# A change to a kernel

A Trainium2 kernel in raw Bass. Each change is traced through the code before it is run; then its result is given, and at the end why.

## The inputs

From the reference program:

~~~python
D_MODEL = 1024
BATCH = 1
SEQ = 256
DEPTH = 1
DEC_BATCH = 8
DEC_SEQ = 8
PAST_LEN = 2048
PAGE_SIZE = 128
MIX_WIDTH = D_MODEL
RET_WIDTH = MIX_WIDTH // 2
RET_HEADS = 4
RET_HEAD_DIM = RET_WIDTH // RET_HEADS
MLSTM_WIDTH = MIX_WIDTH - RET_WIDTH
MLSTM_HEADS = 4
MLSTM_HEAD_DIM = MLSTM_WIDTH // MLSTM_HEADS
CONV_WIDTH = 4
CHUNK = 128
ROPE_BASE = 10000.0
N_EXPERTS = 32
TOP_K = 4
D_FF = D_MODEL
SWIGLU_LIMIT = 7.0
SWIGLU_ALPHA = 1.702
EXPERT_BLOCK = 128
N_MOD = 6
EPS = 1e-6
PROJ_SIZES = (RET_WIDTH, RET_WIDTH, RET_WIDTH, RET_WIDTH, 2 * MLSTM_WIDTH, MLSTM_WIDTH, MLSTM_WIDTH, MLSTM_HEADS, MLSTM_HEADS)
PROJ_COLS = sum(PROJ_SIZES)
kernel_name = 'hybrid_retention_mlstm_moe_step'
_drawn_inputs = setup_inputs
def setup_inputs(seed: int = 0) -> dict:
    key = jax.random.key(seed)
    ks = iter(jax.random.split(key, 32))
    f32 = jnp.float32
    def nrm(shape, scale):
        return jax.random.normal(next(ks), shape, f32) * scale
    return {
        'x_prompt': nrm((BATCH, SEQ, D_MODEL), 1.0),
        'x_sample': nrm((DEC_BATCH, DEC_SEQ, D_MODEL), 1.0),
        'c_prompt': nrm((BATCH, D_MODEL), 1.0),
        'c_sample': nrm((DEC_BATCH, D_MODEL), 1.0),
        'state_ret': nrm((DEPTH, DEC_BATCH, RET_HEADS, RET_HEAD_DIM, RET_HEAD_DIM), 0.5),
        'state_mlstm_c': nrm((DEPTH, DEC_BATCH, MLSTM_HEADS, MLSTM_HEAD_DIM, MLSTM_HEAD_DIM), 0.5),
        'state_mlstm_n': nrm((DEPTH, DEC_BATCH, MLSTM_HEADS, MLSTM_HEAD_DIM), 0.5),
        'state_mlstm_m': nrm((DEPTH, DEC_BATCH, MLSTM_HEADS), 1.0),
        'state_conv': nrm((DEPTH, DEC_BATCH, CONV_WIDTH - 1, 2 * MLSTM_WIDTH), 1.0),
        'w_mod': nrm((DEPTH, D_MODEL, N_MOD * D_MODEL), 0.5 * D_MODEL ** -0.5),
        'b_mod': nrm((DEPTH, N_MOD * D_MODEL), 0.02),
        'g_mix': 1.0 + nrm((DEPTH, D_MODEL), 0.02),
        'g_ffn': 1.0 + nrm((DEPTH, D_MODEL), 0.02),
        'w_in': nrm((DEPTH, D_MODEL, PROJ_COLS), D_MODEL ** -0.5),
        'b_igate': nrm((DEPTH, MLSTM_HEADS), 0.1),
        'b_fgate': jnp.linspace(3.0, 6.0, MLSTM_HEADS, dtype=f32)[None, :] + nrm((DEPTH, MLSTM_HEADS), 0.1),
        'w_conv': nrm((DEPTH, CONV_WIDTH, 2 * MLSTM_WIDTH), CONV_WIDTH ** -0.5),
        'b_conv': nrm((DEPTH, 2 * MLSTM_WIDTH), 0.02),
        'g_ret': 1.0 + nrm((DEPTH, RET_HEADS, RET_HEAD_DIM), 0.02),
        'g_mlstm': 1.0 + nrm((DEPTH, MLSTM_HEADS, MLSTM_HEAD_DIM), 0.02),
        'w_out': nrm((DEPTH, MIX_WIDTH, D_MODEL), MIX_WIDTH ** -0.5),
        'w_router': nrm((DEPTH, D_MODEL, N_EXPERTS), D_MODEL ** -0.5),
        'b_router': nrm((DEPTH, N_EXPERTS), 0.01),
        'w_up': nrm((DEPTH, N_EXPERTS, D_MODEL, 2 * D_FF), D_MODEL ** -0.5),
        'b_up': nrm((DEPTH, N_EXPERTS, 2 * D_FF), 0.02),
        'w_down': nrm((DEPTH, N_EXPERTS, D_FF, D_MODEL), D_FF ** -0.5),
        'b_down': nrm((DEPTH, N_EXPERTS, D_MODEL), 0.02),
        'g_final': 1.0 + nrm((D_MODEL,), 0.02),
    }
def setup_inputs(seed=0):
    import zlib
    import numpy as np
    out = dict(_drawn_inputs(seed))
    spreads = {}
    factors = {'g_ffn': 3.414,
     'g_ret': 7.69,
     'g_mlstm': 8.0,
     'b_router': 5.831,
     'b_up': 8.0,
     'b_down': 33.583,
     'g_final': 9.349}
    for name, (base, spread) in spreads.items():
        noise = np.random.default_rng([zlib.crc32(name.encode()), seed]).standard_normal(out[name].shape)
        drawn = base * np.exp(spread * noise) if base else spread * noise
        out[name] = __import__('jax').numpy.asarray(drawn.astype(out[name].dtype))
    for name, factor in factors.items():
        out[name] = (out[name] * factor).astype(out[name].dtype)
    return out
~~~

## The kernel

This version passes the check below. Parts that the changes do not touch are left out, as marked.

~~~python
import numpy as np
import concourse.bass as bass
from concourse import mybir
from contextlib import ExitStack
D = 1024
KD = D // 128
SEQ, NSEQ, TS = 256, 8, 8
NTOK = SEQ + NSEQ * TS
NT = 3
ROWS = [128, 128, 64]
H = 4
HD = 128
NE = 32
# ... lines 14 to 16 left out
PAST = 2048
BIG_BLOCK = 128
SIZES = (32, 64, 128)
ROUNDS = -(-NTOK // BIG_BLOCK)
SLOT = 4096
def log_gamma():
    return np.log1p(-np.exp2(-5.0 - np.arange(H, dtype=np.float32))).astype(np.float32)
def constant_tables():
# ... lines 25 to 43 left out
    pos = np.stack([i, i + 128, PAST + i % TS], 1).astype(f)
# ... lines 45 to 47 left out
    t["sin"] = np.sin(ang).astype(f).reshape(128, NT * 64)
    idx = np.stack([i, i, i % TS], 1).astype(f)
    length = np.array([128, 128, TS], f)
# ... lines 51 to 57 stand in the diff
def gate_selectors():
    s = np.zeros((128, 4, NTOK), np.float32)
    cond = np.concatenate([np.zeros(SEQ, int), 1 + np.arange(NSEQ * TS) // TS])
# ... lines 61 to 63 left out
def build(nc, a):
    F32, BF, I32, U32 = mybir.dt.float32, mybir.dt.bfloat16, mybir.dt.int32, mybir.dt.uint32
    ALU, ACT, AX = mybir.AluOpType, mybir.ActivationFunctionType, mybir.AxisListType
    X = AX.X
    tabs = constant_tables()
# ... lines 69 to 75 stand in the diff
            n = int(np.prod(shape))
            assert off + n <= WORDS, (off, shape)
            v = mem[:, off:off + n]
            if len(shape) == 1:
                return v
            names = "abcd"[:len(shape)]
            return v.rearrange(f"p ({' '.join(names)}) -> p {' '.join(names)}",
                               **{k: s for k, s in zip(names, shape)})
        def at_bf(off, *shape):
            n = int(np.prod(shape))
            v = mem[:, off:off + n // 2].bitcast(BF)
            if len(shape) == 1:
                return v
            names = "abcd"[:len(shape)]
            return v.rearrange(f"p ({' '.join(names)}) -> p {' '.join(names)}",
                               **{k: s for k, s in zip(names, shape)})
# ... lines 92 to 94 left out
        def take(n):
            o = cursor[0]
            cursor[0] += n
            assert cursor[0] <= WORDS, cursor[0]
            return o
# ... lines 100 to 103 left out
        CW = cursor[0] - C0
        def K(name, *shape):
            v = tabs[name]
# ... lines 107 to 113 stand in the diff
        stat = at(take(160), 160)
        gt = {k: at(take(NT * H), NT, H) for k in
              ("ipre", "fpre", "fabs", "b", "g", "M", "mt", "mprev", "wint", "expm", "wk", "btot", "mlast")}
        igf = at(take(16), 16)
        m0all = at(take(32), NSEQ, H)
        m0tok = at(take(4), 4)
        cdec = at(take(64), 2, 32)
        nT = at(take(64), 2, 32)
        wg = at(take(KD * 8), KD, 8)
# ... lines 123 to 129 stand in the diff
        take(33)
        hr = at(take(4), 4)
        mv2 = at(take(8), H, 2)
        top8 = at(take(24), NT, 8)
        idx8 = mem[:, cursor[0]:cursor[0] + 24].bitcast(U32).rearrange("p (t k) -> p t k", t=NT)
        take(24)
        idxf = at(take(24), NT, 8)
        nmax = at(take(4), 4)
        logit = at(take(96), NT, 32)
        pexp = at(take(96), NT, 32)
        ss = at(take(8), 8)
        halves = at(take(4), 4)
        rs = at(take(8), 8)
        B0 = cursor[0]
        o = B0
        hT = at(o, KD, NTOK)
# ... lines 146 to 156 stand in the diff
        acc = yfin; gateA = yfin; o += 3072
        mo = at(o, NT, 512); rg = at(o + 1536, NT, 512); xin = at(o, NT, D)
        h2p = at_bf(o, 3, NT, D); o += 3072
        rq = at(o, NT, 512); crow = at(o, D); o += 1536
        gateF = at(o, NT, D)
        gnorm = at(o, 2, 512)
        xpp = at(o, KD, 3 + SEQ); xps = at(o + KD * (3 + SEQ), KD, NSEQ, 3 + TS)
        o += KD * (3 + SEQ) + KD * NSEQ * (3 + TS)
# ... lines 165 to 177 stand in the diff
        assert o <= WORDS, o
        o = 4 * SLOT
        S0_near = at(o, 2, NSEQ, HD + 1); bmod = at(o, 12, 128); o += 2 * NSEQ * (HD + 1)
# ... lines 181 to 190 left out
        brows = at(4 * SLOT, 3 * D)
# ... lines 192 to 196 left out
        EARLY = 3
        SPLIT = [(0, 0), (1, 0), (0, 1), (2, 0), (1, 1), (0, 2), (2, 1), (1, 2), (2, 2)]
# ... lines 199 to 203 left out
        def S(name):
            if name not in sems:
                sems[name] = ctx.enter_context(nc.semaphore(name))
            return sems[name]
# ... lines 208 to 220 left out
        def flat(bank0, n):
            return psum[:, bank0:bank0 + -(-n // 512), :].rearrange("p b n -> p (b n)")[:, 0:n]
        def chained(eng, name):
            n = [0]
            def step(ins):
                n[0] += 1
                ins.then_inc(S(name), 1)
                eng.wait_ge(S(name), n[0])
# ... lines 229 to 263 left out
        def tok(t):
            return slice(128 * t, 128 * t + ROWS[t])
        block = ctx.enter_context(nc.Block())
        @block.sync
        def _(sp):
# ... lines 269 to 281 left out
            def load_state(i):
                src = a["state_mlstm_c"] if i >= H else a["state_ret"]
# ... lines 284 to 292 left out
            def expert_chunk(e, c):
                if c < 4:
                    src = a["w_up"][0][e, 256 * c:256 * (c + 1), :].rearrange("(j p) n -> p j n", p=128)
                    dst = at(c * SLOT, 2, 2 * D)
                else:
                    src = a["w_down"][0][e, 512 * (c - 4):512 * (c - 3), :].rearrange("(j p) n -> p j n", p=128)
                    dst = at(c * SLOT, 4, D)
# ... lines 300 to 327 left out
        def _(pe):
# ... lines 329 to 331 left out
            def take_chunk(n):
                pe.wait_ge(loaded[n % 4], 16 * (n // 4 + 1))
                return slot8(n % 4)
# ... lines 335 to 355 left out
            def cumulate():
                pe.wait_ge(S("logf_ready"), 1)
                for t in range(NT):
                    n = ROWS[t]
                    tri = K("tri") if t < 2 else K("triS")
# ... lines 361 to 396 left out
            for n in range(4, 20):
# ... lines 398 to 468 left out
                if name == "rv":
                    for h in range(2 * H):
                        src = (rq, rk)[h // H]
# ... lines 472 to 485 left out
            def scores(g):
                kind, t = GROUPS[g]
                n = ROWS[t]
                src = qkT if kind else rT
# ... lines 490 to 496 left out
            for g, (kind, t) in enumerate(GROUPS):
                n = ROWS[t]
                w = HD + kind
                src = qkT if kind else rT
# ... lines 501 to 553 left out
            pe.transpose(psum[0:4, 0, 128:256], Cst[:, 1, :, HD], ident).then_inc(S("n_rows"), 1)
            def turn_mixed(k, i):
                y = (rg, mo)[k // H]
                if i >= 6:
                    pe.wait_ge(S("evac2"), i - 5)
                for t in range(NT):
                    last = pe.transpose(psum[:, i % 6, tok(t)], y[0:ROWS[t], t, 128 * (k % H):128 * (k % H) + 128],
                                        ident[0:ROWS[t], 0:ROWS[t]])
# ... lines 562 to 573 stand in the diff
            pe.wait_ge(S("y_ready"), 5)
            pe.wait_ge(S("combined"), 6)
            pe.wait_ge(S("n_copied"), 1)
# ... lines 577 to 579 left out
            gate_rows(EARLY, 4)
            pe.wait_ge(S("y_ready"), 6)
# ... lines 582 to 642 stand in the diff
                    for k in range(KD):
                        for part in range(3):
# ... lines 645 to 734 left out
                        pe.wait_ge(S("added"), 3 * its + 2)
                    scatter(its, t)
# ... lines 737 to 742 stand in the diff
                expert(0, e, e, count, count_next)
            most = pe.value_load(counts_i[0:1, NE:NE + 1], min_val=0, max_val=NTOK)
# ... lines 745 to 753 left out
        def _(act):
            for dst, src in ((prow[0:4, :], a["w_conv"][0]), (prow[4:5, :], a["b_conv"]),
                             (prow[5:6, :], a["g_mix"]), (prow[6:7, :], a["g_ffn"]),
                             (prow[7:31, :], a["state_conv"][0].rearrange("b j n -> (b j) n"))):
                act.dma_start(dst, src).then_inc(S("params_in"), 16)
# ... lines 759 to 763 left out
            def evac(name, pairs):
# ... lines 765 to 767 left out
                act.copy(*pairs[-1]).then_inc(S("evacuated"), 1)
# ... lines 769 to 772 left out
            for t in range(4):
                src = a["b_mod"][0].rearrange("(n t j) -> t n j", t=4, j=128)[t]
                act.dma_start(bmod[32 * t:32 * t + 32, :, :], src.partition_broadcast(32)).then_inc(S("bmod_in"), 16)
            act.dma_start(wg[:, :, :], a["w_in"][0][:, 4096:4104].rearrange("(k p) n -> p k n", p=128)).then_inc(S("small_in"), 16)
            act.dma_start(igf[:, 0:4], a["b_igate"][0].partition_broadcast(128)).then_inc(S("small_in"), 16)
            act.dma_start(igf[:, 4:8], a["b_fgate"][0].partition_broadcast(128)).then_inc(S("small_in"), 16)
            act.dma_start(wr[:, :, :], a["w_router"][0].rearrange("(k p) n -> p k n", p=128)).then_inc(S("small_in"), 16)
            act.dma_start(brout, a["b_router"][0].partition_broadcast(128)).then_inc(S("small_in"), 16)
            act.dma_start(m0all[:, :, :], a["state_mlstm_m"][0].partition_broadcast(128)).then_inc(S("small_in"), 16)
            for b in range(NSEQ):
                act.dma_start(m0tok[TS * b:TS * b + TS, :], a["state_mlstm_m"][0][b].partition_broadcast(TS)).then_inc(S("small_in"), 16)
            def evac_mod(n):
                evac(f"mod{n}", [(modr[:, n, :], psum[:, bq(f"mod{n}"), 0:128])])
            def evac_modT(n):
                src = psum[:, bq(f"modT{n}"), 0:128].rearrange("p (t c) -> p t c", t=4)[:, :, 0:9]
# ... lines 788 to 819 left out
            for n in range(4, 20):
# ... lines 821 to 829 left out
                else:
                    for t in range(NT):
                        b = bq(f"{name}_{t}")
                        if name == "mv":
                            def dst(n_, c0, c1):
                                return vaug[0:n_, t, c0 // 128:c1 // 128, 0:128]
                        else:
                            def dst(n_, c0, c1):
                                return DST[name][0:n_, t, c0:c1]
                        if t < 2:
                            src = psum[:, b, :]
                            if name == "mv":
                                src = src.rearrange("p (h e) -> p h e", h=4)
                            evac(f"{name}_{t}", [(dst(128, 0, 512), src)])
                        else:
                            pairs = []
                            for u in range(2):
                                src = psum[64 * u:64 * u + 64, b, 0:256]
                                if name == "mv":
                                    src = src.rearrange("p (h e) -> p h e", h=2)
# ... lines 850 to 892 left out
            act.dma_start(a["m_s"][0], gt["mt"][TS - 1:64:TS, 2, :]).then_inc(S("state_out"), 16)
# ... lines 894 to 897 left out
            for i in range(2 * H):
                act.wait_ge(S("carriedS"), i + 1)
                dst = a["c_s"] if i >= H else a["ret_s"]
# ... lines 901 to 904 left out
            act.copy(tmpB[0:4, 1, :], psum[0:4, 0, 128:256]).then_inc(S("n_copied"), 1)
# ... lines 906 to 910 left out
            act.dma_start(sel.rearrange("p u t -> p (u t)"), a["selectors"]).then_inc(S("sel_in"), 16)
            act.dma_start(x2[:, 0:2, :], a["x_prompt"][0].rearrange("(t p) d -> p t d", p=128)).then_inc(S("x2_in"), 16)
            act.dma_start(x2[0:64, 2, :], a["x_sample"].rearrange("b t d -> (b t) d")).then_inc(S("x2_in"), 16)
            def evac2(i, dst, n, cols=512):
                act.wait_ge(S("proj2"), i + 1)
                act.copy(dst, psum[0:n, i % 6, 0:cols]).then_inc(S("evac2"), 1)
# ... lines 917 to 919 left out
            for t in range(NT):
                for u in range(2):
                    evac2(i, gateA[0:ROWS[t], t, 512 * u:512 * u + 512], ROWS[t])
                    i += 1
            act.wait_ge(S("y_ready"), len(GROUPS))
# ... lines 925 to 953 stand in the diff
                last = act.activation(pexp[0:n, t, :], logit[0:n, t, :], ACT.Exp, bias=nmax[0:n, t:t + 1])
            last.then_inc(S("softmax_exp"), 1)
            def copy_gathered(i, count):
                def copy(slots):
                    act.wait_ge(S("gathered"), i + 1)
                    act.copy(xg[:, :, 0:slots], flat(4, D).rearrange("p (k s) -> p k s", k=KD)[:, :, 0:slots])\
                       .then_inc(S("xg_ready"), 1)
                by_size(act, count, copy)
            def expert(r, e, it, count, count_next):
# ... lines 963 to 968 left out
                def turned(slots):
                    n = 8 * slots
                    act.wait_ge(S("act_turned"), it + 1)
                    act.copy(actT.rearrange("p j s -> p (j s)")[:, 0:n], flat(0, n)).then_inc(S("actT_ready"), 1)
# ... lines 973 to 977 left out
                act.copy(G, psum[:, 7, 0:NTOK]).then_inc(S("G_ready"), 1)
                act.wait_ge(used[4], it + 1)
# ... lines 980 to 988 stand in the diff
                expert(0, e, e, count, count_next)
            most = act.value_load(counts_i[0:1, NE:NE + 1], min_val=0, max_val=NTOK)
# ... lines 991 to 998 left out
            for t in range(NT):
                act.wait_ge(S("x3_ready"), t + 1)
                act.wait_ge(S("squares"), 6 + t)
                act.activation(gt_.rearrange("p u n -> p (u n)")[0:ROWS[t], :], x2[0:ROWS[t], t, :], ACT.Square,
                               accum_out=ss[0:ROWS[t], t:t + 1]).then_inc(S("squares"), 1)
            act.wait_ge(S("y_final"), 2)
            act.dma_start(a["y_prompt"][0].rearrange("(t p) d -> p t d", p=128), x2[:, 0:2, :]).then_inc(S("y_out"), 16)
            act.wait_ge(S("y_final"), 3)
            act.dma_start(a["y_sample"].rearrange("b t d -> (b t) d"), x2[0:64, 2, :]).then_inc(S("y_out"), 16)
# ... lines 1008 to 1011 left out
        def _(pool):
# ... lines 1013 to 1024 left out
            def rstd(out, src, scale):
                step(pool.tensor_scalar(out, src, scale, EPS, ALU.mult, ALU.add))
                return pool.tensor_tensor(out, out, halves[0:out.shape[0], 0:out.shape[1]], ALU.pow)
            def mod_bias(n):
                pool.wait_ge(S("evacuated"), Q[f"mod{n}"] + 1)
                pool.tensor_tensor(modr[:, n, :], modr[:, n, :], bmod[:, n, :], ALU.add).then_inc(S("mod_biased"), 1)
# ... lines 1031 to 1068 left out
            def mask_queries(i):
                q = (qkT if i >= H else rT)[:, i % H, SEQ:NTOK].rearrange("p (b t) -> p b t", b=NSEQ)
                pool.tensor_copy(QM[:, i % 2, :, 0:TS], q).then_inc(S("qmask_ready"), 1)
# ... lines 1072 to 1077 left out
            def head_rstd(g):
                pool.wait_ge(S("moments"), g + 1)
                n = ROWS[GROUPS[g][1]]
                rstd(hr[0:n, :], mv2[0:n, :, 1], 1.0).then_inc(S("head_rstd"), 1)
# ... lines 1082 to 1104 left out
            pool.wait_ge(S("y_ready"), len(GROUPS))
            pool.wait_ge(S("state_out"), 16 * STORES)
            pool.wait_ge(S("S0_out"), 16 * 2 * H)
# ... lines 1108 to 1131 stand in the diff
            def pick_bias(e):
                col = bass.ds(e, 1) if not isinstance(e, int) else slice(e, e + 1)
                pool.tensor_copy(bsel, K("biasrow")[:, col].to_broadcast([128, 128])).then_inc(S("bsel_ready"), 1)
# ... lines 1135 to 1137 left out
            pool.wait_ge(S("counts_ready"), 1)
# ... lines 1139 to 1145 left out
            for t in range(NT):
                pool.wait_ge(S("squares"), 7 + t)
                n = ROWS[t]
                rstd(rs[0:n, t:t + 1], ss[0:n, t:t + 1], 1.0 / D).then_inc(S("rstd3"), 1)
        @block.vector
        def _(dve):
            step = chained(dve, "dve_step")
            TT, TSC, STT = dve.tensor_tensor, dve.tensor_scalar, dve.scalar_tensor_tensor
            dve.wait_ge(S("rstd_ready"), 1)
# ... lines 1155 to 1157 left out
            def modulate(src, coef, n0, g_row, sem):
                step(STT(coef, modT[:, n0 + 8:n0 + 16, :], 1.0,
                         parT[:, :, g_row:g_row + 1].to_broadcast([128, KD, 9]), ALU.add, ALU.mult))
                for k in range(KD):
                    TSC(hT[:, k, 0:SEQ], src[:, k, 0:SEQ], coef[:, k, 0:1], modT[:, n0 + k, 0:1], ALU.mult, ALU.add)
                def seqs(v):
                    return v[:, :, SEQ:NTOK].rearrange("p k (b t) -> p k b t", b=NSEQ)
                def cols(v):
                    return v.unsqueeze(3).to_broadcast([128, KD, NSEQ, TS])
                step(TT(seqs(hT), seqs(src), cols(coef[:, :, 1:9]), ALU.mult))
                TT(seqs(hT), seqs(hT), cols(modT[:, n0:n0 + 8, 1:9]), ALU.add).then_inc(S(sem), 1)
# ... lines 1169 to 1374 left out
            for g in range(len(GROUPS)):
# ... lines 1376 to 1381 left out
                    carry(g + 1)
                norm_end(g)
                if samples:
# ... lines 1385 to 1463 stand in the diff
                    dve.wait_ge(S("gathered"), i)
                sl = K("slots")[:, bass.ds(r * 128, 128)] if not isinstance(r, int) else \
                    K("slots")[:, r * 128:r * 128 + 128]
# ... lines 1467 to 1470 left out
            def expert(r, e, it, count):
# ... lines 1472 to 1482 left out
                def swiglu(slots):
# ... lines 1484 to 1488 left out
                    TSC(g_, gate_in, 7.0, None, ALU.min).then_inc(S("gate_ready"), 1)
                    TSC(l_, lin_in, 7.0, -7.0, ALU.min, ALU.max).then_inc(S("lin_clipped"), 1)
                    dve.wait_ge(S("lin_clipped"), it + 1)
                    dve.wait_ge(S("gate_ready"), it + 1)
                    STT(l_, l_, 1.0, g_, ALU.add, ALU.mult).then_inc(S("lin_gated"), 1)
# ... lines 1494 to 1499 left out
            def add_scattered(it):
                for t in range(NT):
                    dve.wait_ge(S("scattered"), 3 * it + t + 1)
                    v = acc[:, t, :] if t < 2 else acc[:, 2, 0:512]
                    src = flat((6, 4, 6)[t], D if t < 2 else 512)
                    TT(v, v, src, ALU.add).then_inc(S("added"), 1)
                dve.wait_ge(S("added"), 3 * it + 4)
            def finish(its):
# ... lines 1508 to 1513 left out
                for t in range(NT):
                    n = ROWS[t]
                    dve.wait_ge(S("scattered"), 3 * its + t + 1)
                    if t < 2:
                        TT(acc[:, t, :], flat(6 - 2 * t, D), gateF[:, t, :], ALU.mult).then_inc(S("added"), 1)
                        dve.wait_ge(S("added"), 3 * its + 2 + t)
                    else:
                        for u in range(2):
                            cols = slice(512 * u, 512 * u + 512)
                            last = TT(acc[0:64, 2, cols], psum[64 * u:64 * u + 64, 6, :], gateF[0:64, 2, cols], ALU.mult)
# ... lines 1524 to 1530 stand in the diff
                step(TT(pexp[0:n, t, :], pexp[0:n, t, :], route[0:n, t, :], ALU.mult))
                step(dve.reduce_sum(nmax[0:n, t:t + 1], pexp[0:n, t, :], X))
                step(dve.reciprocal(nmax[0:n, t:t + 1], nmax[0:n, t:t + 1]))
                step(TSC(gate[0:n, t, 0:NE], pexp[0:n, t, :], nmax[0:n, t:t + 1], None, ALU.mult))
            for part in range(3):
                dve.wait_ge(S(f"part{part}"), NT)
# ... lines 1537 to 1579 left out
~~~

## The check

Each version is built for the chip and then run in the instruction-level simulator with its race detector on. The run must end, and the outputs must be finite and agree with the reference within bounds. A version can fail by a data race, a semaphore race, a deadlock, NaN or inf, wrong values, a read of memory that it has not written, or a refusal by the build. The simulator fills memory that was never written with NaN and refuses most reads of bytes that still belong to an earlier tile.

## Change 1, to the kernel above

~~~diff
--- before.py
+++ after.py
@@ -51,7 +51,7 @@
     t["qdec"] = np.exp(lg * (idx[:, :, None] + 1)).astype(f).reshape(128, NT * H)
     t["kdec"] = (np.exp(lg * (length[None, :, None] - 1 - idx[:, :, None])) * f(SCALE)).astype(f).reshape(128, NT * H)
     t["seqmask"] = ((i[:, None] // TS) == np.arange(NSEQ)[None, :]).astype(f)
-    t["slots"] = np.tile(np.arange(ROUNDS * 128, dtype=f), (128, 1))
+    t["slots"] = np.tile(np.arange(1, ROUNDS * 128 + 1, dtype=f), (128, 1))
     t["biasrow"] = ((i[:, None] % 32 == np.arange(33)[None, :] % NE) & (i[:, None] // 32 != 1)).astype(f)
     t["eidx"] = np.tile(np.arange(32, dtype=f), (128, 1))
     return {k: np.ascontiguousarray(v.astype(f)) for k, v in t.items()}
@@ -69,7 +69,7 @@
     lg = log_gamma()
     ctx = ExitStack()
     with ctx:
-        WORDS = 53110
+        WORDS = 53200
         mem = ctx.enter_context(nc.sbuf_tensor("mem", [128, WORDS], F32))
         psum = ctx.enter_context(nc.psum_tensor("psum", [128, 8, 512], F32))
         def at(off, *shape):
@@ -107,7 +107,9 @@
             return at(const_off[name], *(shape or (v.shape[1],)))
         ident = K("ident")
         ones = K("ones")
-        cT = at(take(KD * 32), KD, 32)
+        cT_off = take(KD * 32)
+        cT = at(cT_off, KD, 32)
+        P = at_bf(cT_off, NT, 128); bsel = at_bf(cT_off + 192, 128)
         parT = at(take(KD * 32), KD, 32)
         coefA = at(take(KD * 9), KD, 9)
         coefF = at(take(KD * 9), KD, 9)
@@ -123,7 +125,9 @@
         wr = at(take(KD * NE), KD, NE)
         pos = at(take(NT * 33), NT, 33)
         gate = at(take(NT * 33), NT, 33)
-        route = at(take(NT * NE), NT, NE)
+        route = at_bf(take(NT * NE // 2), NT, NE)
+        tri_bf = at_bf(take(64), 128)
+        ones_bf = at_bf(take(64), 128)
         brout = at(take(NE), NE)
         counts = at(take(33), 33)
         counts_i = mem[:, cursor[0]:cursor[0] + 33].bitcast(I32)
@@ -146,11 +150,10 @@
         comb = at(o + 1024, H, HD + 1)
         nrm = at(o + 1540, H, 128)
         xg = at(o, KD, 128)
-        Pg = at(o + 1024, NT, 128); G = at(o + 1408, NTOK); P = at_bf(o + 1728, NT, 128)
-        bsel = at_bf(o + 1920, 128)
+        Pg = at(o + 1024, NT, 128); G = at(o + 1408, NTOK)
         o += KD * NTOK
         modr = at(o, 12, 128)
-        bparts = at_bf(o, 3 * D)
+        yd = at(o, 2, 512)
         o += 1536
         modT = at(o, 48, 9); o += 432
         rk = at(o, NT, 512); rv = at(o + 1536, NT, 512); yfin = at(o, NT, D); prow = at(o + 1536, D)
@@ -165,13 +168,13 @@
         o5 = o
         qkT = at(o, KD, NTOK); o += KD * NTOK
         rT = at(o, KD, NTOK); xnT = rT; o += KD * NTOK
-        x2 = at(o5 + 296, NT, D)
-        sel = at(o5 + 3368, 4, NTOK)
-        xnT2 = at(o5 + 4648, KD, NTOK); lgT = at(o5 + 4648, NTOK)
-        gt_ = at(o5 + 3368, 2, 512); sg = at(o5 + 4392, 2, 512); li = at(o5 + 5416, 2, 512)
-        actT = at(o5 + 6440, KD, 128); yd = at(o5 + 7464, 2, 512)
+        x2 = at(o5 + 200, NT, D)
+        sel = at(o5 + 3272, 4, NTOK)
+        lgT = at(o5 + 4552, NTOK)
+        gt_ = at(o5 + 3272, 2, 512); sg = at(o5 + 4296, 2, 512); li = at(o5 + 5320, 2, 512)
+        actT = at(o5 + 6344, KD, 128); bparts = at_bf(o5 + 7368, 3 * D)
         gfin = li
-        assert o5 + 7464 + 1024 <= WORDS, o5 + 8488
+        assert o5 + 7368 + 1536 <= WORDS, o5 + 8904
         vaug = at(o, NT, H, HD + 1); o += NT * H * (HD + 1)
         Wm = at(o, NT, H, 128); o += 1536
         tmpA = at(o, H, 128); o += 512
@@ -562,12 +565,19 @@
                 last.then_inc(S("proj2"), 1)
             def gate_rows(i0, n0):
                 i = i0
+                late = i0 > EARLY
                 for t in range(NT):
                     for n in range(2):
-                        if i >= 6:
+                        if late:
+                            if i >= i0 + 2:
+                                pe.wait_ge(S("evac2"), i - 1)
+                            else:
+                                pe.wait_ge(S("residual"), 5 + i - i0)
+                        elif i >= 6:
                             pe.wait_ge(S("evac2"), i - 5)
+                        b = 6 + i % 2 if late else i % 6
                         for u in range(4):
-                            last = pe.matmul(psum[0:ROWS[t], i % 6, 128 * u:128 * u + 128], sel[:, u, tok(t)],
+                            last = pe.matmul(psum[0:ROWS[t], b, 128 * u:128 * u + 128], sel[:, u, tok(t)],
                                              modr[:, n0 + n, :], start=True, stop=True)
                         last.then_inc(S("proj2"), 1)
                         i += 1
@@ -582,61 +592,82 @@
             for k in range(EARLY, KD):
                 turn_mixed(k, k + 6)
             pe.wait_ge(S("evac2"), KD + 6)
-            for t in range(NT):
-                for u in range(2):
-                    i = 2 * t + u
-                    w = take_chunk(20 + u)
-                    if i >= 2:
-                        pe.wait_ge(S("residual"), i - 1)
-                    for k in range(KD):
-                        if t < 2:
-                            last = pe.matmul(psum[:, 6 + u, :], hT[:, k, tok(t)], w[:, k, :],
-                                             start=(k == 0), stop=(k == KD - 1))
-                            continue
-                        for v in range(2):
-                            last = pe.matmul(psum[64 * v:64 * v + 64, 6 + u, 0:256], hT[:, k, tok(t)],
-                                             w[:, k, 256 * v:256 * v + 256], start=(k == 0), stop=(k == KD - 1))
-                    last.then_inc(S("outproj"), 1)
+            def out_product(t, u):
+                i = 2 * t + u
+                w = take_chunk(20 + u)
+                if i >= 2:
+                    pe.wait_ge(S("residual"), i - 1)
+                for k in range(KD):
+                    if t < 2:
+                        last = pe.matmul(psum[:, 6 + u, :], hT[:, k, tok(t)], w[:, k, :],
+                                         start=(k == 0), stop=(k == KD - 1))
+                        continue
+                    for v in range(2):
+                        last = pe.matmul(psum[64 * v:64 * v + 64, 6 + u, 0:256], hT[:, k, tok(t)],
+                                         w[:, k, 256 * v:256 * v + 256], start=(k == 0), stop=(k == KD - 1))
+                last.then_inc(S("outproj"), 1)
+            def turn_normed(t):
+                n = ROWS[t]
+                pe.wait_ge(S("xn2_ready"), t + 1)
+                if t:
+                    pe.wait_ge(S("h2_ready"), t)
+                for k in range(KD):
+                    last = pe.transpose(flat(0, D)[:, 128 * k:128 * k + n], yfin[0:n, t, 128 * k:128 * k + 128],
+                                        ident[0:n, 0:n])
+                last.then_inc(S("xn2_turned"), 1)
+            def route_tile(t):
+                pe.wait_ge(S("h2_ready"), t + 1)
+                for k in range(KD):
+                    last = pe.matmul(psum[0:32, 4, tok(t)], wr[:, k, :], hT[:, k, tok(t)],
+                                     start=(k == 0), stop=(k == KD - 1))
+                last.then_inc(S("routerT"), 1)
+            def turn_logits(t):
+                n = ROWS[t]
+                pe.wait_ge(S("lgT_ready"), t + 1)
+                pe.transpose(psum[0:n, 5, 32 * t:32 * t + 32], lgT[0:32, tok(t)], ident[0:32, 0:32])\
+                    .then_inc(S("logits"), 1)
+            def turn_rows(t):
+                pe.wait_ge(S("h2_ready"), t + 1)
+                if t:
+                    pe.wait_ge(S("part0"), t)
+                    pe.wait_ge(S("rest0"), t)
+                for k in range(KD):
+                    last = pe.transpose(flat(2, D)[0:ROWS[t], 128 * k:128 * k + 128], hT[:, k, tok(t)], ident)
+                last.then_inc(S("h2_rows"), 1)
+            def place_tile(t):
+                n = ROWS[t]
+                pe.wait_ge(S("route_ready"), t + 1)
+                for s in range(t):
+                    pe.matmul(psum[0:n, 5, 128 + 32 * t:160 + 32 * t], ones_bf[:, 0:n], route[:, s, :],
+                              start=(s == 0), stop=False)
+                pe.matmul(psum[0:n, 5, 128 + 32 * t:160 + 32 * t], tri_bf[0:n, 0:n], route[0:n, t, :],
+                          start=(t == 0), stop=True)
+                pe.matmul(psum[:, 0, 0:32], ones_bf[0:n, :], route[0:n, t, :], start=(t == 0),
+                          stop=(t == NT - 1)).then_inc(S("places"), 1)
+            out_product(0, 0)
+            out_product(0, 1)
+            out_product(1, 0)
+            turn_normed(0)
+            out_product(1, 1)
+            route_tile(0)
+            turn_rows(0)
+            out_product(2, 0)
+            turn_logits(0)
+            out_product(2, 1)
             pe.wait_ge(S("outproj"), 6)
             pe.nop().then_inc(used[0], 1)
             pe.nop().then_inc(used[1], 1)
+            turn_normed(1)
+            route_tile(1)
+            turn_normed(2)
+            turn_rows(1)
+            turn_logits(1)
+            route_tile(2)
+            turn_rows(2)
+            turn_logits(2)
+            for t in range(NT):
+                place_tile(t)
             gate_rows(KD + 6, 10)
-            pe.wait_ge(S("xn2_ready"), 3)
-            i = KD + 12
-            for k in range(KD):
-                pe.wait_ge(S("evac2"), i - 5)
-                for t in range(NT):
-                    last = pe.transpose(psum[:, i % 6, tok(t)], yfin[0:ROWS[t], t, 128 * k:128 * k + 128],
-                                        ident[0:ROWS[t], 0:ROWS[t]])
-                last.then_inc(S("proj2"), 1)
-                i += 1
-            pe.wait_ge(S("h2_ready"), 1)
-            for k in range(KD):
-                last = pe.matmul(psum[0:32, 6, 0:NTOK], wr[:, k, :], hT[:, k, :], start=(k == 0), stop=(k == KD - 1))
-            last.then_inc(S("routerT"), 1)
-            for t in range(NT):
-                pe.wait_ge(S("evac2"), KD * 2 + 12)
-                if t == 2:
-                    pe.wait_ge(S("rest0"), 1)
-                for k in range(KD):
-                    b = 2 * (t % 2) + k // 4
-                    last = pe.transpose(psum[0:ROWS[t], b, 128 * (k % 4):128 * (k % 4) + 128], hT[:, k, tok(t)], ident)
-                last.then_inc(S("h2_rows"), 1)
-            pe.wait_ge(S("lgT_ready"), 1)
-            for t in range(NT):
-                last = pe.transpose(psum[0:ROWS[t], 7, 32 * t:32 * t + 32], lgT[0:32, tok(t)], ident[0:32, 0:32])
-            last.then_inc(S("logits"), 1)
-            pe.wait_ge(S("route_ready"), 1)
-            for t in range(NT):
-                n = ROWS[t]
-                for s in range(t):
-                    pe.matmul(psum[0:n, 6, 32 * t:32 * t + 32], ones[:, 0:n], route[:, s, :], start=(s == 0), stop=False)
-                pe.matmul(psum[0:n, 6, 32 * t:32 * t + 32], K("tri")[0:n, 0:n], route[0:n, t, :],
-                          start=(t == 0), stop=True)
-            for s in range(NT):
-                last = pe.matmul(psum[:, 6, 96:128], ones[0:ROWS[s], :], route[0:ROWS[s], s, :], start=(s == 0),
-                                 stop=(s == NT - 1))
-            last.then_inc(S("places"), 1)
             def gather(i, count):
                 def products(slots):
                     pe.wait_ge(S("P_ready"), i + 1)
@@ -737,6 +768,7 @@
             for part in range(3):
                 pe.wait_ge(S(f"part{part}"), NT)
             gather(0, None)
+            pe.wait_ge(S("counts_ready"), 1)
             with pe.Fori(0, NE) as e:
                 count = pe.value_load(counts_i[0:1, bass.ds(e, 1)], min_val=0, max_val=NTOK)
                 count_next = pe.value_load(counts_i[0:1, bass.ds(e + 1, 1)], min_val=0, max_val=NTOK)
@@ -925,29 +957,44 @@
             for k in range(EARLY, KD):
                 evac2(i, hT[:, k, :], 128, NTOK)
                 i += 1
-            for t in range(NT):
+            def square_tile(t):
                 act.wait_ge(S("residual"), 2 * t + 2)
                 act.wait_ge(S("squares"), 3 + t)
-                act.activation(yd.rearrange("p u n -> p (u n)")[0:ROWS[t], :], x2[0:ROWS[t], t, :], ACT.Square,
+                act.activation(li.rearrange("p u n -> p (u n)")[0:ROWS[t], :], x2[0:ROWS[t], t, :], ACT.Square,
                                accum_out=ss[0:ROWS[t], 3 + t:4 + t]).then_inc(S("squares"), 1)
-            for t in range(NT):
-                for u in range(2):
-                    evac2(i, gateF[0:ROWS[t], t, 512 * u:512 * u + 512], ROWS[t])
-                    i += 1
-            for k in range(KD):
-                evac2(i, xnT2[:, k, :], 128, NTOK)
-                i += 1
-            act.wait_ge(S("routerT"), 1)
-            act.copy(lgT[0:32, :], psum[0:32, 6, 0:NTOK]).then_inc(S("lgT_ready"), 1)
-            for t, part in SPLIT:
+            def copy_logits(t):
+                act.wait_ge(S("routerT"), t + 1)
+                act.copy(lgT[0:32, tok(t)], psum[0:32, 4, tok(t)]).then_inc(S("lgT_ready"), 1)
+            def take_part(t, part):
                 n = ROWS[t]
                 if part == 0:
                     act.wait_ge(S("h2_rows"), t + 1)
-                    src = flat(2 * (t % 2), D)[0:n]
+                    src = flat(2, D)[0:n]
                 else:
                     act.wait_ge(S(f"rest{part - 1}"), t + 1)
                     src = yfin[0:n, t, :]
                 act.copy(h2p[0:n, part, t, :], src).then_inc(S(f"part{part}"), 1)
+            square_tile(0)
+            square_tile(1)
+            copy_logits(0)
+            take_part(0, 0)
+            take_part(0, 1)
+            square_tile(2)
+            take_part(0, 2)
+            copy_logits(1)
+            take_part(1, 0)
+            copy_logits(2)
+            take_part(2, 0)
+            take_part(1, 1)
+            take_part(1, 2)
+            take_part(2, 1)
+            take_part(2, 2)
+            for t in range(NT):
+                for u in range(2):
+                    act.wait_ge(S("proj2"), i + 1)
+                    act.copy(gateF[0:ROWS[t], t, 512 * u:512 * u + 512], psum[0:ROWS[t], 6 + i % 2, :])\
+                        .then_inc(S("evac2"), 1)
+                    i += 1
             act.wait_ge(S("softmax_in"), 1)
             for t in range(NT):
                 n = ROWS[t]
@@ -980,9 +1027,11 @@
                 act.wait_ge(used[5], it + 1)
                 act.copy(yd.rearrange("p u n -> p (u n)"), flat(2, D)).then_inc(S("y_copied"), 1)
             act.wait_ge(S("P_zero"), 1)
+            act.wait_ge(S("yd_zero"), 1)
             act.nop().then_inc(S("G_ready"), 1)
             act.nop().then_inc(S("y_copied"), 1)
             copy_gathered(0, None)
+            act.wait_ge(S("counts_ready"), 1)
             with act.Fori(0, NE) as e:
                 count = act.value_load(counts_i[0:1, bass.ds(e, 1)], min_val=0, max_val=NTOK)
                 count_next = act.value_load(counts_i[0:1, bass.ds(e + 1, 1)], min_val=0, max_val=NTOK)
@@ -1108,24 +1157,27 @@
             for q in range(4):
                 pool.dma_start(brows[32 * q:32 * q + 32, 0:2 * D], a["b_up"][0]).then_inc(S("brows_in"), 16)
                 pool.dma_start(brows[32 * q:32 * q + 32, 2 * D:3 * D], a["b_down"][0]).then_inc(S("brows_in"), 16)
-            pool.wait_ge(S("squares"), 6)
-            rstd(rs[:, 0:3], ss[:, 3:6], 1.0 / D).then_inc(S("rstd_ready"), 1)
-            pool.wait_ge(S("residual"), 6)
-            pool.wait_ge(S("rstd_ready"), 2)
             step(pool.memset(h2p[64:128, :, 2, :], 0.0))
+            pool.memset(P, 0.0)
+            pool.tensor_copy(tri_bf, K("tri"))
+            pool.tensor_copy(ones_bf, ones).then_inc(S("P_zero"), 1)
             pool.wait_ge(S("brows_in"), 16 * 8)
-            pool.wait_ge(S("proj2"), KD + 12)
             step(pool.tensor_copy(bparts, brows))
             step(pool.tensor_tensor(brows[64:128, :], brows[64:128, :], bparts[64:128, :], ALU.subtract))
+            step(pool.tensor_copy(bparts[64:128, :], brows[64:128, :]))
+            for t in range(NT):
+                pool.wait_ge(S("squares"), 4 + t)
+                n = ROWS[t]
+                rstd(rs[0:n, t:t + 1], ss[0:n, 3 + t:4 + t], 1.0 / D).then_inc(S("rstd_ready"), 1)
+                pool.wait_ge(S("rstd_ready"), 2 + t)
+                if t == 0:
+                    step(pool.tensor_tensor(brows[96:128, :], brows[96:128, :], bparts[96:128, :], ALU.subtract))
+                    pool.tensor_copy(bparts[96:128, :], brows[96:128, :]).then_inc(S("bias_split"), 1)
+                    pool.wait_ge(S("bias_split"), 1)
             pool.wait_ge(S("h2_rows"), NT)
             pool.memset(G, 0.0)
-            pool.memset(yd, 0.0)
-            pool.memset(P, 0.0).then_inc(S("P_zero"), 1)
-            pool.wait_ge(S("P_zero"), 1)
-            step(pool.tensor_copy(bparts[64:128, :], brows[64:128, :]))
-            step(pool.tensor_tensor(brows[96:128, :], brows[96:128, :], bparts[96:128, :], ALU.subtract))
-            pool.tensor_copy(bparts[96:128, :], brows[96:128, :]).then_inc(S("bias_split"), 1)
-            pool.wait_ge(S("bias_split"), 1)
+            pool.wait_ge(S("proj2"), KD + 12)
+            pool.memset(yd, 0.0).then_inc(S("yd_zero"), 1)
             def expert(r, e, it):
                 pool.wait_ge(used[4], it + 1)
                 pick_bias(e + 1)
@@ -1385,79 +1437,98 @@
                     carry(g + 1)
                 if more:
                     combine(g + 1)
+            step(STT(coefF, modT[:, 32:40, :], 1.0, parT[:, :, 6:7].to_broadcast([128, KD, 9]), ALU.add, ALU.mult))
+            step(dve.memset(pos, 0.0))
             dve.wait_ge(S("x2_in"), 32)
             dve.wait_ge(S("evac2"), KD + 6)
-            for t in range(NT):
-                n = ROWS[t]
-                for u in range(2):
-                    i = 2 * t + u
-                    dve.wait_ge(S("outproj"), i + 1)
-                    xs = x2[0:n, t, 512 * u:512 * u + 512]
-                    ga = gateA[0:n, t, 512 * u:512 * u + 512]
-                    if t < 2:
-                        step(TT(ga, psum[0:n, 6 + u, :], ga, ALU.mult))
-                    else:
-                        for v in range(2):
-                            gv = ga[:, 256 * v:256 * v + 256]
-                            last = TT(gv, psum[64 * v:64 * v + 64, 6 + u, 0:256], gv, ALU.mult)
-                        step(last)
-                    TT(xs, xs, ga, ALU.add).then_inc(S("residual"), 1)
-            dve.wait_ge(S("rstd_ready"), 2)
-            for t in range(NT):
+            def residual(t, u):
+                n = ROWS[t]
+                dve.wait_ge(S("outproj"), 2 * t + u + 1)
+                xs = x2[0:n, t, 512 * u:512 * u + 512]
+                ga = gateA[0:n, t, 512 * u:512 * u + 512]
+                if t < 2:
+                    step(TT(ga, psum[0:n, 6 + u, :], ga, ALU.mult))
+                else:
+                    for v in range(2):
+                        gv = ga[:, 256 * v:256 * v + 256]
+                        last = TT(gv, psum[64 * v:64 * v + 64, 6 + u, 0:256], gv, ALU.mult)
+                    step(last)
+                TT(xs, xs, ga, ALU.add).then_inc(S("residual"), 1)
+            def normalise(t):
+                dve.wait_ge(S("rstd_ready"), 2 + t)
                 TSC(yfin[0:ROWS[t], t, :], x2[0:ROWS[t], t, :], rs[0:ROWS[t], t:t + 1], None, ALU.mult)\
                     .then_inc(S("xn2_ready"), 1)
-            dve.wait_ge(S("evac2"), 2 * KD + 12)
-            modulate(xnT2, coefF, 24, 6, "h2_ready")
+            def modulate_tile(t):
+                dve.wait_ge(S("xn2_turned"), t + 1)
+                src = flat(0, D).rearrange("p (k s) -> p k s", k=KD)
+                if t < 2:
+                    for k in range(KD):
+                        last = TSC(hT[:, k, tok(t)], src[:, k, :], coefF[:, k, 0:1], modT[:, 24 + k, 0:1],
+                                   ALU.mult, ALU.add)
+                    last.then_inc(S("h2_ready"), 1)
+                    return
+                def seqs(v):
+                    return v.rearrange("p k (b t) -> p k b t", b=NSEQ)
+                def cols(v):
+                    return v.unsqueeze(3).to_broadcast([128, KD, NSEQ, TS])
+                dst = seqs(hT[:, :, SEQ:NTOK])
+                step(TT(dst, seqs(src[:, :, 0:64]), cols(coefF[:, :, 1:9]), ALU.mult))
+                TT(dst, dst, cols(modT[:, 24:32, 1:9]), ALU.add).then_inc(S("h2_ready"), 1)
             def leave_rest(t, part):
                 n = ROWS[t]
                 dve.wait_ge(S(f"part{part}"), t + 1)
                 rest = yfin[0:n, t, :]
-                before = rest if part else flat(2 * (t % 2), D)[0:n]
+                before = rest if part else flat(2, D)[0:n]
                 TT(rest, before, h2p[0:n, part, t, :], ALU.subtract).then_inc(S(f"rest{part}"), 1)
-            leave_rest(0, 0)
-            leave_rest(1, 0)
-            leave_rest(0, 1)
-            dve.wait_ge(S("logits"), 1)
-            for t in range(NT):
-                n = ROWS[t]
-                TT(logit[0:n, t, :], psum[0:n, 7, 32 * t:32 * t + 32], brout[0:n, :], ALU.add)\
-                    .then_inc(S("logits_biased"), 1)
-            leave_rest(2, 0)
-            dve.wait_ge(S("logits_biased"), NT)
-            for t in range(NT):
-                last = dve.max(top8[0:ROWS[t], t, :], logit[0:ROWS[t], t, :])
-            step(last)
-            for t in range(NT):
-                dve.max_index(idx8[0:ROWS[t], t, :], top8[0:ROWS[t], t, :], logit[0:ROWS[t], t, :])
-                last = TSC(nmax[0:ROWS[t], t:t + 1], top8[0:ROWS[t], t, 0:1], -1.0, None, ALU.mult)
-            last.then_inc(S("softmax_in"), 1)
-            dve.wait_ge(S("softmax_in"), 1)
-            for t in range(NT):
-                last = dve.tensor_copy(idxf[0:ROWS[t], t, :], idx8[0:ROWS[t], t, :])
-            step(last)
-            for k in range(4):
-                for t in range(NT):
-                    n = ROWS[t]
+            def choose(t):
+                n = ROWS[t]
+                dve.wait_ge(S("logits"), t + 1)
+                step(TT(logit[0:n, t, :], psum[0:n, 5, 32 * t:32 * t + 32], brout[0:n, :], ALU.add))
+                step(dve.max(top8[0:n, t, :], logit[0:n, t, :]))
+                dve.max_index(idx8[0:n, t, :], top8[0:n, t, :], logit[0:n, t, :])
+                last = TSC(nmax[0:n, t:t + 1], top8[0:n, t, 0:1], -1.0, None, ALU.mult)
+                if t == NT - 1:
+                    last.then_inc(S("softmax_in"), 1)
+                    dve.wait_ge(S("softmax_in"), 1)
+                else:
+                    step(last)
+                step(dve.tensor_copy(idxf[0:n, t, :], idx8[0:n, t, :]))
+                for k in range(4):
                     if k == 0:
                         last = TSC(route[0:n, t, :], K("eidx")[0:n, :], idxf[0:n, t, 0:1], None, ALU.is_equal)
                     else:
                         last = STT(route[0:n, t, :], K("eidx")[0:n, :], idxf[0:n, t, k:k + 1], route[0:n, t, :],
                                    ALU.is_equal, ALU.add)
-                if k < 3:
-                    step(last)
-            last.then_inc(S("route_ready"), 1)
-            leave_rest(1, 1)
-            leave_rest(2, 1)
-            step(dve.memset(pos, 0.0))
-            dve.wait_ge(S("places"), 1)
+                    if k < 3:
+                        step(last)
+                last.then_inc(S("route_ready"), 1)
+            def locate(t):
+                n = ROWS[t]
+                dve.wait_ge(S("places"), t + 1)
+                dve.wait_ge(S("route_ready"), t + 1)
+                return TT(pos[0:n, t, 0:NE], psum[0:n, 5, 128 + 32 * t:160 + 32 * t], route[0:n, t, :], ALU.mult)
+            residual(0, 0)
+            residual(0, 1)
+            normalise(0)
+            residual(1, 0)
+            modulate_tile(0)
+            residual(1, 1)
+            normalise(1)
+            leave_rest(0, 0)
+            residual(2, 0)
+            leave_rest(0, 1)
+            residual(2, 1)
+            modulate_tile(1)
+            normalise(2)
+            choose(0)
+            modulate_tile(2)
+            leave_rest(1, 0)
+            choose(1)
+            leave_rest(2, 0)
+            choose(2)
             for t in range(NT):
-                n = ROWS[t]
-                last = TT(pos[0:n, t, 0:NE], psum[0:n, 6, 32 * t:32 * t + 32], route[0:n, t, :], ALU.mult)
+                last = locate(t)
             step(last)
-            step(TSC(pos, pos, -1.0, None, ALU.add))
-            step(dve.tensor_copy(counts[:, 0:NE], psum[:, 6, 96:128]))
-            step(dve.reduce_max(counts[:, NE:NE + 1], counts[:, 0:NE], X))
-            dve.tensor_copy(counts_i, counts).then_inc(S("counts_ready"), 1)
             dve.wait_ge(S("P_zero"), 1)
             def one_hot(r, e, i):
                 if not isinstance(i, int) or i > 0:
@@ -1524,7 +1595,11 @@
                         finish_step(last)
                     TT(x2[0:n, t, :], x2[0:n, t, :], acc[0:n, t, :], ALU.add).then_inc(S("x3_ready"), 1)
             one_hot(0, 0, 0)
-            dve.wait_ge(S("route_ready"), 1)
+            leave_rest(1, 1)
+            leave_rest(2, 1)
+            step(dve.tensor_copy(counts[:, 0:NE], psum[:, 0, 0:32]))
+            step(dve.reduce_max(counts[:, NE:NE + 1], counts[:, 0:NE], X))
+            dve.tensor_copy(counts_i, counts).then_inc(S("counts_ready"), 1)
             dve.wait_ge(S("softmax_exp"), 1)
             for t in range(NT):
                 n = ROWS[t]
~~~

### Trace

1. Hunks in order.
- `slots` starts at 1. WORDS 53110→53200. P and bsel move onto cT.
- route becomes bf16; tri_bf and ones_bf are added.
- bparts moves to o5+7368, yd onto modr; x2, sel, lgT, gt_, sg, li and actT shift by 96 words.
- PE: late `gate_rows` uses banks 6/7. The output product, transposes, router and places go per tile: banks 0-1 (xn2_turned), 4 (routerT), 5 (logits and places), 2-3 (h2_rows), 0 (counts). PE and ACT gain counts_ready waits.
- ACT: squares, logit copies and parts are per tile, then gateF.
- Pool: the zeroing of h2p and P and the bias split come earlier; rstd is per tile; yd_zero is new.
- DVE: residual, normalise, modulate and choose are per tile; the "-1" goes; the counts move after `one_hot`.

2. Space. 53200·4 = 212800 bytes, against about 208 KiB usable per the Trainium skill's SBUF page. The takes grow by 48+64+64−96 = 80 words, and WORDS by 90. P needs 192 words and bsel 64, together cT's 256. bparts ends at o5+8904, guarded by the assert. This fits, provided no left-out line allocates more SBUF.

3. Does dropping the -1 break the selection? pos is the inclusive place, 1 and up where routed and 0 elsewhere; column 32 stays 0 from `step(dve.memset(pos, 0.0))`. Slots 1..384 never equal 0, so the unrouted never match. Counts and places are sums of 0/1 in bf16 operands with fp32 PSUM, exact. Both matmul operands are bf16.

4. Are tri_bf and ones_bf ready for `place_tile`, which waits only on `route_ready`? Pool copies them before the `rstd` of its per-tile loop. DVE's `normalise(0)` waits rstd_ready 2, and route_ready comes later on DVE. The chained steps after the copies carry completion, so the order holds.

5. Early `pool.memset(h2p[64:128, :, 2, :], 0.0)`: h2p overlays mo, rg and rq while PE still turns rg and mo. Part 0, t=2 is words 1024..1536, which is mo[t=2]; part 1 is rg[t=2]; part 2 is rq[t=2], past crow's 1024 words. Only partitions 64-127 are written, and `y[0:ROWS[t], t, ...]` reads 64 rows at t=2. Disjoint.

6. bparts covers Wm's tail and tmpA. Pool waits y_ready, state_out and S0_out first. `STORES` is set in left-out lines, so which stores it counts cannot be read.

7. hT in place: `modulate_tile(0)` writes columns 0:128 after xn2_turned 1, behind both tile-0 products on PE; `out_product(1,1)` reads 128:256. Tile 1 waits xn2_turned 2, behind all products. yfin shares gateA: `normalise(t)` needs rstd 2+t, from squares 4+t, from residual 2t+2, so gateA tile t is spent. G lies over hT and is zeroed after h2_rows 3, which follows `route_tile(2)` on PE. All ordered.

8. Late gate banks: i=14 (bank 6) waits residual 5; i=15 (bank 7) residual 6; i=16 evac2 15, meaning index 14 was copied; i=19 evac2 18, index 17. ACT reads `6 + i % 2`. Matches.

9. Cycles. PE `turn_normed(0)` needs rstd 2, from ACT's first square; satisfied after residual 2. DVE `leave_rest(0,0)` needs part0 1, from `turn_rows(0)`, which needs h2_ready 1, set earlier. ACT's square_tile(2) needs residual 6; DVE reaches it after part1 1, which ACT issued earlier. PE turn_logits(0) needs lgT_ready 1, before that square. `leave_rest(2,0)` needs part0 3, from `turn_rows(2)`, which needs rest0 2, already given. take_part(1,2) needs rest1 2, after `one_hot`, which needs places 3; PE reaches places before gate_rows. No cycle appears.

10. Bank 4: `route_tile(1)` writes columns 128:256 while ACT may read 0:128? PE passes `turn_logits(0)` first, waiting lgT_ready 1; route_tile(2) follows the wait for 2. Closed. Banks 2-3: turn_rows(t) waits part0 t and rest0 t. Banks 0-1: turn_normed waits h2_ready t. The bank 0 counts follow h2_ready 3, and accumulate with a single start, uninterrupted in that bank. The counts are read before counts_ready, which PE awaits before the expert loop.

11. Bank 5. DVE's choose(0) reads `psum[0:n, 5, 32 * t:32 * t + 32]` after logits 1. PE next writes bank 5 in turn_logits(1). What lies between on PE, apart from the chunk load and its own outproj 6: residual 4, xn2_ready 2 and 3, h2_ready 1 and 2, part0 1, rest0 1, lgT_ready 2. On DVE all of those precede choose(0): `modulate_tile(1)`, `normalise(2)`, then `choose(0)`. lgT_ready 2 needs only routerT 2. So no wait makes the write of columns 32:64 follow the read of columns 0:32, in the same bank and quadrants.

12. The same holds further on. turn_logits(2) has h2_ready 3 and rest0 2, both before choose(1)'s read. place_tile(0) waits route_ready 1, which covers choose(0) but not choose(1) or choose(2).
Worst is the end: choose(2) raises route_ready to 3, which releases place_tile(2) on PE: three matmuls into columns 192:224. DVE moves straight on to `locate(0)`, whose `dve.wait_ge(S("places"), t + 1)` asks only for places 1, and reads columns 128:160. PE writes while DVE reads one bank. Columns are disjoint, so bytes never clash; the Trainium skill's PSUM page says a different address in the same bank and quadrant still collides, and that TensorE and VectorE there must be ordered by bank. The removed version read only after all logits, and after all places.

13. Counts moved: PE and ACT gain explicit waits, and Pool had one. Sync's reads of counts_i are left out. `softmax_in` rises once, at t=2, after all logits.

14. Weighing: layout, values and waits close, apart from left-out users. The one fault is bank 5: unordered PE writes and DVE reads at choose and at locate, likely overlapping in time at locate(0) against place_tile(2). If the detector judges by bytes alone this would go unseen and the outputs would be right; judged by bank, it is the first failure. The forecast is a PSUM bank conflict, with real doubt.

Verdict before the run: it fails with a data race (chance of passing: 42 in 100).

### Result

The version failed with a data race.

~~~text
PsumBankConflict: PSUM bank conflict (core 0): PE WRITE(psum) and the earlier DVE READ(psum) both use PSUM bank 5, partitions 0-31, and nothing orders them: the earlier instruction is DVE instruction #354 and engine PE is only synchronized with DVE instructions through #353.
Prior Instruction I-3932 : DVE TensorTensor wait:S[logits]>=1 out=[dt.float32@mem_set+29073:[[53200, 128], [1, 32]]] in=[dt.float32@psum_set+2560:[[4096, 128], [1, 32]], dt.float32@mem_set+28887:[[53200, 128], [1, 32]]] op=AluOpType.add  update:S[dve_step]++1
Current Instruction I-1594 :  PE Matmult wait:S[lgT_ready]>=2 out=[dt.float32@psum_set+2592:[[4096, 128], [1, 32]]] in=[dt.float32@mem_set+24576:[[53200, 32], [1, 32]], dt.float32@mem_set+48949:[[53200, 32], [1, 128]]] start_tensor_calc=True stop_tensor_calc=True is_transpose=True tile_size=(32, 128) tile_position=(0, 0)  update:S[logits]++1
~~~

## Trying a fix

Steps 11 and 12 found it: DVE #354, choose(0), reads bank 5 at 2560; I-1594, turn_logits(1), writes 2592. `place_tile` and `locate` need order too. Separately, gateF ends at o5+296 but x2 starts at o5+200, so ACT overwrites x2; x2 moves back, with room found in wg and coefA.

~~~diff
--- before.py
+++ after.py
@@ -112,5 +112,6 @@
         P = at_bf(cT_off, NT, 128); bsel = at_bf(cT_off + 192, 128)
         parT = at(take(KD * 32), KD, 32)
-        coefA = at(take(KD * 9), KD, 9)
+        coefA_off = take(KD * 9)
+        coefA = at(coefA_off, KD, 9)
         coefF = at(take(KD * 9), KD, 9)
         stat = at(take(160), 160)
@@ -122,11 +123,12 @@
         cdec = at(take(64), 2, 32)
         nT = at(take(64), 2, 32)
-        wg = at(take(KD * 8), KD, 8)
+        wg_off = take(KD * 8)
+        wg = at(wg_off, KD, 8)
         wr = at(take(KD * NE), KD, NE)
         pos = at(take(NT * 33), NT, 33)
         gate = at(take(NT * 33), NT, 33)
         route = at_bf(take(NT * NE // 2), NT, NE)
-        tri_bf = at_bf(take(64), 128)
-        ones_bf = at_bf(take(64), 128)
+        tri_bf = at_bf(wg_off, 128)
+        ones_bf = at_bf(coefA_off, 128)
         brout = at(take(NE), NE)
         counts = at(take(33), 33)
@@ -169,11 +171,11 @@
         qkT = at(o, KD, NTOK); o += KD * NTOK
         rT = at(o, KD, NTOK); xnT = rT; o += KD * NTOK
-        x2 = at(o5 + 200, NT, D)
-        sel = at(o5 + 3272, 4, NTOK)
-        lgT = at(o5 + 4552, NTOK)
-        gt_ = at(o5 + 3272, 2, 512); sg = at(o5 + 4296, 2, 512); li = at(o5 + 5320, 2, 512)
-        actT = at(o5 + 6344, KD, 128); bparts = at_bf(o5 + 7368, 3 * D)
+        x2 = at(o5 + 296, NT, D)
+        sel = at(o5 + 3368, 4, NTOK)
+        lgT = at(o5 + 4648, NTOK)
+        gt_ = at(o5 + 3368, 2, 512); sg = at(o5 + 4392, 2, 512); li = at(o5 + 5416, 2, 512)
+        actT = at(o5 + 6440, KD, 128); bparts = at_bf(o5 + 7464, 3 * D)
         gfin = li
-        assert o5 + 7368 + 1536 <= WORDS, o5 + 8904
+        assert o5 + 7464 + 1536 <= WORDS, o5 + 9000
         vaug = at(o, NT, H, HD + 1); o += NT * H * (HD + 1)
         Wm = at(o, NT, H, 128); o += 1536
@@ -625,4 +627,6 @@
                 n = ROWS[t]
                 pe.wait_ge(S("lgT_ready"), t + 1)
+                if t:
+                    pe.wait_ge(S("logits_biased"), t)
                 pe.transpose(psum[0:n, 5, 32 * t:32 * t + 32], lgT[0:32, tok(t)], ident[0:32, 0:32])\
                     .then_inc(S("logits"), 1)
@@ -637,5 +641,5 @@
             def place_tile(t):
                 n = ROWS[t]
-                pe.wait_ge(S("route_ready"), t + 1)
+                pe.wait_ge(S("route_ready"), NT)
                 for s in range(t):
                     pe.matmul(psum[0:n, 5, 128 + 32 * t:160 + 32 * t], ones_bf[:, 0:n], route[:, s, :],
@@ -1484,5 +1488,7 @@
                 n = ROWS[t]
                 dve.wait_ge(S("logits"), t + 1)
-                step(TT(logit[0:n, t, :], psum[0:n, 5, 32 * t:32 * t + 32], brout[0:n, :], ALU.add))
+                TT(logit[0:n, t, :], psum[0:n, 5, 32 * t:32 * t + 32], brout[0:n, :], ALU.add)\
+                    .then_inc(S("logits_biased"), 1)
+                dve.wait_ge(S("logits_biased"), t + 1)
                 step(dve.max(top8[0:n, t, :], logit[0:n, t, :]))
                 dve.max_index(idx8[0:n, t, :], top8[0:n, t, :], logit[0:n, t, :])
@@ -1505,5 +1511,5 @@
             def locate(t):
                 n = ROWS[t]
-                dve.wait_ge(S("places"), t + 1)
+                dve.wait_ge(S("places"), NT)
                 dve.wait_ge(S("route_ready"), t + 1)
                 return TT(pos[0:n, t, 0:NE], psum[0:n, 5, 128 + 32 * t:160 + 32 * t], route[0:n, t, :], ALU.mult)
~~~

Every bank 5 write now follows the read before it, and every place read follows the last place write. Each new wait is met by work already ahead of it, so no cycle appears. The message's 48949 gives o5 = 44269; 128 words fewer make 44141, and bparts ends at 53141, within 53200. The risk is a left-out late use of wg or coefA, or another hidden overlap of bparts. Chance of passing: 70 in 100.

The patched version passed the check.

The run confirms that the patched version passes; it was not run on a chip. The bank 5 waits cure the reported fault. `place_tile(0)` and `place_tile(1)` wait `route_ready` at `NT`, somewhat more order than `logits_biased` at `NT` would give, so their products no longer overlap tile 2's route building. No run tested the layout hunks alone: the gateF overlap rests on the printed offsets, while reusing `wg` and `coefA` rests on a guess at left-out lines.

## Why change 1 failed

The rule that decides the case is on the Trainium skill's PSUM page: two engines must be ordered per bank and 32-partition quadrant, even where their columns are disjoint. In the first kernel one `logits` increment followed all three transposes, and one `places` increment followed all the place products, so DVE read only when PE had finished that batch.

A chip could be harmed too: by the same page, an overlap in time raises `PSUM_COLLISION` and mostly corrupts the read. Whether this pair overlaps there was not run.

The trace in hindsight. Step 11 decided it, and its pair is the reported one. Its remark that `lgT_ready` 2 "needs only routerT 2" leaves out ACT's queue order (`residual` 6 and `rest1` 1 come first), but both precede `choose(0)` on DVE, so its conclusion stands.

The result settles step 14's doubt: between two engines in PSUM the checker judges by bank and 32-partition quadrant, not by bytes alone.

Two of step 12's further pairs, `turn_logits(2)` against `choose(1)` and `place_tile(2)` against `locate(0)`, were not reported, but the printed lines leave them unordered. The patched version orders both.

Steps 1 and 2 passed over an overlap, so step 14's "The one fault is bank 5" does not hold by the printed offsets. gateF takes 3072 words, while `o` advances by 2072 + 704 = 2776 before `o5`, so gateF ends at o5+296. With x2 at o5+200, the last 96 columns of gateF's tile 2 lie on x2's tile 0, in partitions 0 to 63. ACT writes them before `finish` adds to x2. No run isolated this.

Steps 2, 6 and 13 rested partly on left-out lines (other SBUF allocations, the `STORES` count, Sync's reads of `counts_i`) and said so.

To carry over. When a change splits one batched PSUM write and read into per-tile pieces that share a bank and a 32-partition quadrant, check that each TensorE write there is ordered before or after every access of another engine, even where the columns are disjoint. When it also shifts a buffer, check its new range against every buffer that holds live data at the same time, not only the total.
